# A change to a kernel

A Trainium2 kernel in Tile for eight cores. Each change is traced through the code before it is run; then its result is given, and at the end why.

## The inputs

From the reference program:

~~~python
D_MODEL = 1024
BATCH = 1
SEQ = 512
DEPTH = 1
D_SC = 512
SC_KERNEL = 3
D_POOL = 512
POOL_WINDOWS = (2, 4, 8, 16)
N_POOL_GROUPS = 4
POOL_GROUP = D_POOL // N_POOL_GROUPS
POOL_OUT_GROUP = D_MODEL // N_POOL_GROUPS
D_CONF = 512
CONF_KERNEL = 31
N_DIFF_HEADS = 4
DIFF_HEAD_DIM = 64
D_DIFF_QK = N_DIFF_HEADS * 2 * DIFF_HEAD_DIM
D_DIFF_V = N_DIFF_HEADS * 2 * DIFF_HEAD_DIM
Q_BLOCK = 128
N_BRANCHES = 4
N_IN = 3 * D_SC + D_POOL + 2 * D_CONF + 2 * D_DIFF_QK + D_DIFF_V + N_BRANCHES * D_MODEL
D_FF = 2816
FFN_KERNEL = 3
EPS = 1e-6
kernel_name = "hybrid_parallel_gated_mixers"
_first_inputs = setup_float32
_narrow_inputs = setup_float32
~~~

The reference program's inputs, by name, type and shape, before any split over the cores:

~~~text
x: bfloat16 [1, 512, 1024]
mix_norm: bfloat16 [1, 1024]
w_in: bfloat16 [1, 1024, 8704]
sc_conv: bfloat16 [1, 3, 512]
sc_out: bfloat16 [1, 512, 1024]
pool_w: bfloat16 [1, 4, 128, 256]
pool_scale: bfloat16 [1, 1024]
conf_conv: bfloat16 [1, 31, 512]
conf_conv_b: bfloat16 [1, 512]
conf_ln_g: bfloat16 [1, 512]
conf_ln_b: bfloat16 [1, 512]
conf_out: bfloat16 [1, 512, 1024]
q_norm: bfloat16 [1, 64]
k_norm: bfloat16 [1, 64]
lambda_q1: bfloat16 [1, 64]
lambda_k1: bfloat16 [1, 64]
lambda_q2: bfloat16 [1, 64]
lambda_k2: bfloat16 [1, 64]
diff_subln: bfloat16 [1, 128]
diff_out: bfloat16 [1, 512, 1024]
w_o: bfloat16 [1, 1024, 1024]
ffn_norm: bfloat16 [1, 1024]
ffn_up: bfloat16 [1, 1024, 5632]
ffn_conv: bfloat16 [1, 3, 5632]
ffn_down: bfloat16 [1, 2816, 1024]
~~~

## The kernel

This version passes the check below.

~~~python
import numpy as np
from concourse import bass, mybir
from concourse.libnrt import ArmIdentity
from concourse.kernels.custom_comms.operand import get_peer_info
BF = mybir.dt.bfloat16
FP16 = mybir.dt.float16
F32 = mybir.dt.float32
ALL = ("core_a", "core_b", "hbm")
Q4 = ("core_a", "core_b")
GROUP = [list(range(8))]
ACT = mybir.ActivationFunctionType
OP = mybir.AluOpType
EPS = 1e-6
NEG = -1e30
HALO = 32
OWN = 256
LOC = HALO + OWN
S = 512
def input_shard_spec():
    return {
        "sc_conv": (None, None, Q4),
        "sc_out": (None, None, Q4),
        "pool_w": (None, Q4, None, None),
        "pool_scale": (None, Q4),
        "conf_conv": (None, None, Q4),
        "conf_conv_b": (None, Q4),
        "conf_ln_g": (None, Q4),
        "conf_ln_b": (None, Q4),
        "conf_out": (None, None, Q4),
        "diff_out": (None, None, Q4),
        "ffn_down": (None, ALL, None),
    }
def _cores():
    return {a.logical: a.pa for a in (ArmIdentity(k, n=128) for k in range(128))}
def _bf16(a):
    import ml_dtypes
    return np.ascontiguousarray(a.astype(ml_dtypes.bfloat16))
def _masks():
    out = np.zeros((2, 128, 896), np.float32)
    row = np.arange(128)[:, None]
    for h in range(2):
        for c0, n, r0 in ((0, 384, 0), (384, 512, 128)):
            out[h, :, c0:c0 + 256] = 0.0 if h else -NEG
            out[h, :, c0 + 256:c0 + n] = np.where(np.arange(n - 256)[None] <= row + r0, 0.0, -NEG)
    return out
def _halo():
    out = np.ones((2, 96, 1), np.float32)
    out[0, 0:HALO] = 0.0
    return out
def _bands():
    out = np.zeros((8, 128, 512), np.float32)
    s = np.arange(128)[:, None]
    t = np.arange(128)[None, :]
    for g, w in enumerate((2, 4, 8, 16)):
        inside = (s <= t) & (s > t - w)
        edge = inside / np.minimum(t + 1, w) - (s == t)
        inner = inside / w - (s == t)
        before = (s - 128 > t - w) / w
        for h in range(2):
            o = out[2 * g + h]
            o[:, 0:128] = inner if h else edge
            o[:, 128:256] = inner
            o[:, 256:384] = before
            if h:
                o[0:HALO, 384:512] = before[128 - HALO:]
    return out
def kernel(tc, ins, outs):
    nc = tc.nc
    pid = nc.partition_id()
    q4 = nc.snap(pid // 2)
    half = nc.snap(pid % 2)
    E = mybir.EngineType
    with tc.sbuf_pool(name="sb", bufs=1) as pool, tc.psum_pool(name="ps", bufs=7) as psum:
        with tc.manual_schedule(engines={E.PE, E.DVE, E.Activation, E.Pool, E.SP}):
            _body(tc, nc, pool, psum, ins, outs, pid, q4, half)
def _body(tc, nc, pool, psum, ins, outs, pid, q4, half):
    def sb(shape, name, dt=BF, tag=None):
        return pool.tile(shape, dt, name=name, tag=tag or name)
    def ps():
        return psum.tile([128, 512], F32, name="ps", tag="ps")
    def psb(dt=BF):
        return psum.tile([128, 1024], dt, name="psb", tag="ps")
    mm, tr = nc.tensor.matmul, nc.tensor.transpose
    V, A, P = nc.vector, nc.scalar, nc.gpsimd
    AX = mybir.AxisListType.X
    I32 = mybir.dt.int32
    ident_d = nc.inline_tensor(_bf16(np.eye(128)), name="ident_c")
    masks_d = nc.inline_tensor(_bf16(_masks()), name="masks_c")
    bands_d = nc.inline_tensor(_bf16(_bands()), name="bands_c")
    halo_d = nc.inline_tensor(_halo(), name="halo_c")
    xw = sb([96, 3, 1024], "xw")
    ident = sb([128, 128], "ident")
    hm = sb([96, 1], "hm", F32)
    ones_bf = sb([128, 512], "ones_bf")
    V.memset(ones_bf[:, 0:128], 1.0)
    V.memset(ones_bf[:, 128:], 1.0)
    junk = sb([128, 1024], "junk")
    xin = ins["x"][0]
    nc.sync.dma_start(out=xw[:, 1, :], in_=xin[bass.ds(half * 256 + 64, 96), :])
    nc.gpsimd.dma_start(out=ident[:], in_=ident_d[:, :])
    nc.scalar.dma_start(out=xw[HALO:96, 0, :], in_=xin[bass.ds(half * 256, 64), :])
    A.activation(junk[:, 0:1], ones_bf[:, 0:1], ACT.Sqrt)
    nc.sync.dma_start(out=xw[0:HALO, 0, :], in_=xin[bass.ds(half * 224, HALO), :])
    nc.scalar.dma_start(out=xw[:, 2, :], in_=xin[bass.ds(half * 256 + 160, 96), :])
    nc.scalar.dma_start(out=hm[:], in_=halo_d[bass.ds(half, 1), :, :].rearrange("o p n -> (o p) n"))
    parB = sb([32, 128], "parB")
    V.memset(parB[:], 0.0)
    eps = sb([128, 1], "eps", F32)
    V.memset(eps[:], EPS)
    nhalf = sb([128, 2], "nhalf", F32)
    V.memset(nhalf[:], -0.5)
    qTz = sb([128, 2, 256], "qTz", FP16)
    V.memset(qTz[:], 0.0)
    parA = sb([8, 128], "parA")
    parC = sb([31, 128], "parC")
    parD = sb([10, 128], "parD")
    parK = sb([2, 128], "parK")
    fcv = sb([6, 352], "fcv")
    nc.gpsimd.dma_start(out=parC[:, :], in_=ins["conf_conv"][0])
    nc.gpsimd.dma_start(out=parA[:, :], in_=ins["mix_norm"][0].rearrange("(k p) -> k p", p=128))
    R = {n: i for i, n in enumerate(("conf_conv_b", "conf_ln_g", "conf_ln_b", "diff_subln",
                                     "lambda_q1", "lambda_k1", "lambda_q2", "lambda_k2", "sc_conv"))}
    def prow(eng, n, cols=128, c0=0, rows=1):
        src = ins[n][0] if rows > 1 else ins[n][:, :]
        return eng.dma_start(out=parB[R[n]:R[n] + rows, c0:c0 + cols], in_=src)
    for n in ("conf_conv_b", "lambda_q1", "lambda_k1", "lambda_q2", "lambda_k2"):
        prow(nc.gpsimd, n, 64 if n[0] == "l" else 128)
    chain = []
    def load(out, in_, depth=3):
        d = nc.sync.dma_start(out=out, in_=in_)
        if len(chain) >= depth:
            tc.add_manual_dep(d.ins, chain[-depth].ins.name, mybir.DependencyInfo(mybir.DependencyClass.Sync, mybir.DependencyReason.DATA), reason="pace")
        chain.append(d)
    wz_src = ins["w_in"][0][:, 0:4608].rearrange("(k p) (i q n) -> p k i q n", p=128, i=9, q=4)
    wz = sb([128, 8, 9, 128], "wz")
    slot = {"q": 0, "k": 1, "a": 2, "g": 3, "v": 4, "pool": 5, "b": 6, "c": 7, "x": 8}
    col = {"b": 0, "c": 1, "x": 2, "pool": 3, "a": 4, "g": 5, "q": 6, "k": 7, "v": 8}
    def load_z(n):
        load(out=wz[:, :, slot[n], :], in_=wz_src[:, :, col[n], bass.ds(q4, 1), :], depth=2 if n in "cxb" else 4)
    def wzt(n, k):
        return wz[:, k, slot[n], :]
    masks = sb([128, 896], "masks")
    bands = sb([128, 512], "bands")
    for n in ("q", "k", "g"):
        load_z(n)
    for d in range(2):
        nc.sync.dma_start(out=parK[0:1, 64 * d:64 * d + 64], in_=ins["q_norm"][:, :])
        nc.sync.dma_start(out=parK[1:2, 64 * d:64 * d + 64], in_=ins["k_norm"][:, :])
    for n in ("a", "v", "pool", "c"):
        load_z(n)
    nc.sync.dma_start(out=masks[:], in_=masks_d[bass.ds(half, 1), :, :].rearrange("o p n -> (o p) n"))
    load_z("x")
    load_z("b")
    wg = sb([128, 8, 4, 256], "wg")
    wg_src = ins["w_in"][0][:, 4608:8704].rearrange("(k p) (b q n) -> p k b q n", p=128, b=4, q=4)
    def load_g(b):
        for k in (0, 4):
            load(out=wg[:, k:k + 4, b, :], in_=wg_src[:, k:k + 4, b, bass.ds(q4, 1), :])
    load_g(1)
    nc.sync.dma_start(out=bands[:], in_=bands_d[bass.ds(pid, 1), :, :].rearrange("o p n -> (o p) n"))
    pw = sb([128, 256], "pw")
    nc.sync.dma_start(out=pw[:], in_=ins["pool_w"][0, 0])
    nc.sync.dma_start(out=parD[0:2, :], in_=ins["pool_scale"][0].rearrange("(a p) -> a p", p=128))
    nc.sync.dma_start(out=parD[2:10, :], in_=ins["ffn_norm"][0].rearrange("(k p) -> k p", p=128))
    fc_src = ins["ffn_conv"][0].rearrange("t (g n) -> t g n", g=2)
    wout = {}
    xo = sb([64, 1024], "xo")
    for t, (n, b) in enumerate((("sc_out", 0), ("conf_out", 2), ("diff_out", 3))):
        load_g(b)
        wout[n] = sb([128, 4, 256], n)
        load(out=wout[n][:], in_=ins[n][0].rearrange("(q p) n -> p q n", p=128))
        nc.sync.dma_start(out=fcv[2 * t:2 * t + 2, :], in_=fc_src[t, :, bass.ds(pid * 352, 352)])
    for h in range(2):
        nc.sync.dma_start(out=xo[h * 32:(h + 1) * 32, :], in_=ins["x"][0, bass.ds(pid * 32 + h * 256, 32), :])
    wo = sb([128, 8, 1024], "wo")
    wo_src = ins["w_o"][0].rearrange("(k p) n -> p k n", p=128)
    for n in range(0, 1024, 256):
        for k in (0, 4):
            load(out=wo[:, k:k + 4, n:n + 256], in_=wo_src[:, k:k + 4, n:n + 256], depth=3)
    wup = sb([128, 8, 2, 352], "wup")
    wup_src = ins["ffn_up"][0].rearrange("(k p) (g n) -> p k g n", p=128, g=2)
    FT = [(0, 128), (128, 128), (256, 96)]
    wdn = sb([128, 3, 1024], "wdn")
    def held(d, after):
        tc.add_manual_dep(d.ins, after.ins.name, mybir.DependencyInfo(mybir.DependencyClass.Sync, mybir.DependencyReason.DATA), reason="late")
    def load_wup(parts, after):
        for j, (g, k) in enumerate(parts):
            load(out=wup[:, k:k + 4, g, :], in_=wup_src[:, k:k + 4, g, bass.ds(pid * 352, 352)])
            if j == 0:
                held(chain[-1], after)
    def load_wdn(after):
        for i, (o, n) in enumerate(FT):
            load(out=wdn[0:n, i, :], in_=ins["ffn_down"][0, o:o + n, :])
            if i == 0:
                held(chain[-1], after)
    stall = sb([128, 8, 4], "stall", F32)
    gat = sb([128, 8, OWN], "gat")
    gsc = sb([128, 8, OWN], "gsc")
    gcf = sb([128, 8, OWN], "gcf")
    mrow = [sb([128, 8, 32], f"mrow{a}") for a in range(2)]
    kT = sb([128, 512], "kT", FP16)
    vpeer = sb([128, 2, 128], "vpeer")
    import contextlib
    es = contextlib.ExitStack()
    cc = es.enter_context(tc.collective(replica_groups=GROUP, shared_outs=[t[:] for t in (stall, gsc, gat, gcf, *mrow, kT, vpeer)], sems=8))
    cores = _cores()
    def to_peer(out, in_, sem):
        for arm in tc.SwitchCoreId([mybir.EngineType.Pool], n=128):
            to = get_peer_info(arm.pa, cores[arm.logical ^ 1])
            cc.remote_dma(out, in_, remote_sem=sem, pid=to.peer_pid, routing_id=to.peer_routing_id, dma_engine_mask=to.peer_dma_mask)
    REP = "R p f -> S p R f"
    def rsqrt_pool(out, ssum, mul, n):
        V.tensor_scalar(out, ssum, mul, EPS, OP.mult, OP.add)
        P.tensor_tensor(out, out, nhalf[0:out.shape[0], 0:n], OP.pow)
    warm = psum.tile([128, 512], F32, name="warm", tag="warm", bufs=1)
    def warm_up(n):
        for _ in range(n):
            mm(warm[:], ones_bf[:, 0:128], ones_bf[:], start=True, stop=True)
    warm_up(3)
    ident16 = sb([128, 128], "ident16", FP16)
    V.tensor_copy(ident16[:], ident[:])
    ppA = sb([128, 8], "ppA", F32)
    wcol = sb([128, 31], "wcol")
    parps = psb()
    tr(parps[:, 0:31], parC[:, :], ident[0:31, 0:31])
    warm_up(1)
    tr(parps[:, 32:40], parA[:, :], ident[0:8, 0:8])
    warm_up(2)
    dconv = sb([128, 31, 128], "dconv")
    def diag_pool(j0, n):
        P.affine_select(dconv[:, j0:j0 + n, :], wcol[:, j0:j0 + n].unsqueeze(2).broadcast_to([128, n, 128]),
                        pattern=[[0, n], [1, 128]], compare_op=OP.is_equal, fill=0.0, base=0, channel_multiplier=-1)
    ssum = sb([128, 6], "ssum", F32)
    rstd = sb([128, 3], "rstd", F32)
    junk2 = sb([128, 512], "junk2")
    diag = sb([96, 3, 96], "diag", FP16)
    hL = sb([128, 8, LOC], "hL", FP16)
    hps = [ps() for _ in range(7)] + [warm]
    def squares(t):
        A.activation(junk[0:96, 0:512], xw[:, t, 0:512], ACT.Square, scale=1.0 / 32, accum_out=ssum[0:96, t:t + 1])
        V.tensor_tensor_reduce(junk2[0:96, :], xw[:, t, 512:], xw[:, t, 512:], 1.0 / 1024, EPS, OP.mult, OP.add, ssum[0:96, 3 + t:4 + t])
    def root(t):
        A.activation(rstd[0:96, t:t + 1], ssum[0:96, t:t + 1], ACT.Sqrt, bias=ssum[0:96, 3 + t:4 + t])
    def scaled_identity(t):
        V.reciprocal(rstd[0:96, t:t + 1], rstd[0:96, t:t + 1])
        if t == 0:
            V.tensor_scalar(diag[:, t, :], ident[0:96, 0:96], rstd[0:96, t:t + 1], hm[:, 0:1], OP.mult, OP.mult)
        else:
            V.tensor_scalar(diag[:, t, :], ident[0:96, 0:96], rstd[0:96, t:t + 1], None, OP.mult)
    def transpose_own(t):
        for k in range(8):
            mm(hps[k][:, t * 96:(t + 1) * 96], xw[:, t, k * 128:(k + 1) * 128], diag[:, t, :], start=True, stop=True)
    squares(1)
    root(1)
    squares(0)
    V.tensor_copy(wcol[:], parps[:, 0:31])
    V.tensor_copy(ppA[:], parps[:, 32:40])
    scaled_identity(1)
    root(0)
    squares(2)
    scaled_identity(0)
    root(2)
    scaled_identity(2)
    for t in (1, 0, 2):
        transpose_own(t)
        if t == 1:
            for k in range(2):
                mm(hps[k][:, LOC:512], ones_bf[:, 0:128], ones_bf[:, 0:512 - LOC], start=True, stop=True)
    diag_pool(0, 16)
    diag_pool(16, 15)
    prow(nc.gpsimd, "sc_conv", rows=3)
    for n in ("diff_subln", "conf_ln_g", "conf_ln_b"):
        prow(nc.gpsimd, n)
    for k in range(8):
        if k % 2 == 0:
            V.tensor_scalar(hL[:, k, :], hps[k][:, 0:LOC], ppA[:, k:k + 1], None, OP.mult)
        else:
            A.activation(hL[:, k, :], hps[k][:, 0:LOC], ACT.Copy, scale=ppA[:, k:k + 1])
    kq = ps()
    for t in range(2):
        for k in range(8):
            mm(kq[:, t * 256:(t + 1) * 256], hL[:, k, HALO + t * 128:HALO + (t + 1) * 128],
               wz[:, k, 0:2, :].rearrange("p a b -> p (a b)"), start=k == 0, stop=k == 7)
    ksq = sb([128, 512], "ksq")
    kss = sb([128, 8], "kss", F32)
    krs = sb([128, 8], "krs", F32)
    A.activation(junk[:, 0:1], ones_bf[:, 0:1], ACT.Tanh)
    A.activation(ksq[:], kq[:], ACT.Square)
    V.tensor_reduce(kss[:], ksq[:].rearrange("p (t d) -> p t d", d=64), AX, OP.add)
    aps, gps = ps(), ps()
    NC_ = OWN + 30
    for k in range(8):
        mm(gps[:, 0:NC_], wzt("g", k), hL[:, k, 2:LOC], start=k == 0, stop=k == 7)
    kgps = psb()
    tr(kgps[:, 0:2], parK[:], ident[0:2, 0:2])
    for k in range(8):
        mm(aps[:, 0:NC_], wzt("a", k), hL[:, k, 2:LOC], start=k == 0, stop=k == 7)
    th = sb([128, NC_], "th")
    A.activation(th[:], gps[:, 0:NC_], ACT.Tanh, scale=0.5)
    xv = sb([128, 8], "nx", F32)
    y = sb([128, 8], "ny", F32)
    t_ = sb([128, 8], "nt", F32)
    kqn = sb([128, 512], "kqn", FP16)
    yg = sb([128, NC_], "yg")
    kgc = sb([128, 2], "kgc", F32)
    kg = sb([128, 1], "kg", F32)
    V.tensor_scalar(xv[:], kss[:], 1.0 / 64, EPS, OP.mult, OP.add)
    V.tensor_scalar(t_[:].bitcast(I32), xv[:].bitcast(I32), 1, None, OP.logical_shift_right)
    V.tensor_scalar(y[:].bitcast(I32), t_[:].bitcast(I32), -1.0, float(0x5F3759DF), OP.mult, OP.add)
    NIT = 3
    for it in range(NIT):
        V.tensor_tensor(t_[:], y[:], y[:], OP.mult)
        V.scalar_tensor_tensor(t_[:], t_[:], -0.5, xv[:], OP.mult, OP.mult)
        V.scalar_tensor_tensor(krs[:] if it == NIT - 1 else y[:], t_[:], 1.5, y[:], OP.add, OP.mult)
        if it == 1:
            V.tensor_copy(kgc[:], kgps[:, 0:2])
    V.tensor_scalar(kg[:], kgc[:, 0:1], kgc[:, 1:2], -0.125, OP.mult, OP.mult)
    V.tensor_tensor(kqn[:].rearrange("p (t d) -> p t d", d=64), kq[:].rearrange("p (t d) -> p t d", d=64),
                    krs[:].unsqueeze(2).broadcast_to([128, 8, 64]), OP.mult)
    V.scalar_tensor_tensor(yg[:], th[:], 1.0, aps[:, 0:NC_], OP.add, OP.mult)
    vz = sb([128, 2, 2, 128], "vz")
    def vz_rows(i):
        v_ = ps()
        for t in range(2):
            for k in range(8):
                mm(v_[:, t * 128:t * 128 + 128], hL[:, k, HALO + t * 128:HALO + (t + 1) * 128], wz[:, k, 4 + i, :], start=k == 0, stop=k == 7)
        A.copy(vz[:, i, :, :], v_[:, 0:256].rearrange("p (t n) -> p t n", t=2))
    vz_rows(0)
    to_peer(vpeer[:], vz[:, 0, :, :], cc.sems[6])
    vz_rows(1)
    ktp = psb(FP16)
    for i in range(4):
        tr(ktp[:, i * 128:(i + 1) * 128], kqn[:, i * 128:(i + 1) * 128], ident16[:])
    cps = ps()
    for j in range(16):
        mm(cps[:, 0:OWN], dconv[:, j, :], yg[:, j:j + OWN], start=j == 0, stop=False)
    ktv = ktp[:, 0:512].rearrange("p (t qk n) -> p t qk n", t=2, qk=2)
    V.tensor_scalar(kT[:, 256:512].rearrange("p (t n) -> p t n", t=2), ktv[:, :, 1, :], kg[:, 0:1], None, OP.mult)
    V.tensor_copy(qTz[0:64, 0, :].rearrange("p (t n) -> p t n", t=2), ktv[0:64, :, 0, :])
    V.tensor_copy(qTz[64:128, 1, :].rearrange("p (t n) -> p t n", t=2), ktv[64:128, :, 0, :])
    to_peer(kT[:, 0:256], kT[:, 256:512], cc.sems[5])
    for j in range(16, 31):
        mm(cps[:, 0:OWN], dconv[:, j, :], yg[:, j:j + OWN], start=False, stop=j == 30)
    pp = sb([128, 32], "pp", F32)
    parps = psb()
    tr(parps[:, 0:32], parB[:], ident[0:32, 0:32])
    V.tensor_copy(pp[:], parps[:, 0:32])
    def par(n, i=0, p=128):
        return pp[0:p, R[n] + i:R[n] + i + 1]
    lp = sb([64, 2], "lp")
    V.tensor_tensor(lp[:, 0:1], par("lambda_q1", p=64), par("lambda_k1", p=64), OP.mult)
    V.tensor_tensor(lp[:, 1:2], par("lambda_q2", p=64), par("lambda_k2", p=64), OP.mult)
    yc2 = sb([128, 2 * OWN], "yc2")
    A.activation(yc2[:, 0:OWN], cps[:, 0:OWN], ACT.Identity, bias=par("conf_conv_b"), scale=0.5)
    A.activation(yc2[:, OWN:], yc2[:, 0:OWN], ACT.Square)
    ccps, cxps, cbps = ps(), ps(), ps()
    def sc_mm(p_, n, lo):
        for k in range(8):
            mm(p_[:, 0:LOC - lo], wzt(n, k), hL[:, k, lo:LOC], start=k == 0, stop=k == 7)
    sc_mm(ccps, "c", 30)
    c_sb = sb([128, 258], "c_sb")
    A.copy(c_sb[:], ccps[:, 0:258])
    lps = ps()
    mm(lps[:, 0:2], ones_bf[0:64, 0:128], lp[:], start=True, stop=True)
    le = sb([128, 2], "le", F32)
    A.activation(le[:], lps[:, 0:2], ACT.Exp)
    nlam = sb([128, 1], "nlam", F32)
    V.tensor_scalar(nlam[:], le[:, 1:2], le[:, 0:1], -0.2, OP.subtract, OP.add)
    hzp = ps()
    for k in range(8):
        mm(hzp[0:HALO, 0:128], hL[:, k, 0:HALO], wzt("pool", k), start=k == 0, stop=k == 7)
    zph = sb([HALO, 128], "zph")
    A.copy(zph[:], hzp[0:HALO, 0:128])
    stp = lps
    for i in range(4):
        mm(stp[:, 4 + i:5 + i], yc2[:, i * 128:(i + 1) * 128], ones_bf[:, 0:1], start=True, stop=True)
    st = sb([128, 4], "st", F32)
    V.tensor_copy(st[:], stp[:, 4:8])
    cc.wait_inc(cc.sems[5], 16, acquire=[kT[:, 0:256]])
    cc.remote_dma_broadcast_einops(stall[:], st[:], remote_sem=cc.sems[0], repeat=REP)
    sc_mm(cxps, "x", 30)
    tiles = ((0, 384), (1, 512))
    rl = sb([128, 4], "rl", F32)
    lsum = sb([128, 4], "lsum", F32)
    nmx = sb([128, 4], "nmx", F32)
    p_t = []
    for t, nk in tiles:
        for m in range(2):
            i = t * 2 + m
            sps = ps()
            mm(sps[:, 0:nk], qTz[:, m, t * 128:(t + 1) * 128], kT[:, 0:nk], start=True, stop=True)
            ns = sb([128, nk], f"ns{i}", F32)
            V.tensor_tensor_reduce(ns[:], masks[:, t * 384:t * 384 + nk], sps[:, 0:nk], 1.0, 3.0e38, OP.add, OP.min, nmx[:, i:i + 1])
            p = sb([128, nk], f"p{i}")
            A.activation(p[:], ns[:], ACT.Exp, bias=nmx[:, i:i + 1], scale=-1.0, accum_out=lsum[:, i:i + 1])
            p_t.append(p)
    a_sb = []
    def softmax_out(t, nk):
        V.reciprocal(rl[:, 2 * t:2 * t + 2], lsum[:, 2 * t:2 * t + 2])
        a1 = sb([128, nk], f"a1{t}")
        V.tensor_scalar(a1[:], p_t[2 * t][:], rl[:, 2 * t:2 * t + 1], None, OP.mult)
        a2 = sb([128, nk], f"a2{t}")
        V.tensor_scalar(a2[:], p_t[2 * t + 1][:], rl[:, 2 * t + 1:2 * t + 2], nlam[:, 0:1], OP.mult, OP.mult)
        a = sb([128, nk], f"a{t}")
        V.tensor_tensor(a[:], a1[:], a2[:], OP.add)
        a_sb.append(a)
    softmax_out(*tiles[0])
    softmax_out(*tiles[1])
    cc.wait_inc(cc.sems[6], 16, acquire=[vpeer[:]])
    cc.wait_inc(cc.sems[0], 16, acquire=[stall[:]])
    sc_mm(cbps, "b", 32)
    tot = sb([128, 4], "tot", F32)
    V.tensor_reduce(tot[:], stall[:].rearrange("p (q h) f -> p h f q", h=2)[:, bass.ds(half, 1), :, :], AX, OP.add)
    mv = sb([128, 6], "mv", F32)
    V.tensor_scalar(mv[:, 0:2], tot[:, 0:2], 1.0 / 512, None, OP.mult)
    V.tensor_tensor(mv[:, 2:4], mv[:, 0:2], mv[:, 0:2], OP.mult)
    V.scalar_tensor_tensor(mv[:, 2:4], tot[:, 2:4], 1.0 / 512, mv[:, 2:4], OP.mult, OP.subtract)
    rsqrt_pool(mv[:, 4:6], mv[:, 2:4], 1.0, 2)
    cx = sb([128, 258], "cx")
    V.tensor_tensor(cx[:], c_sb[:], cxps[:, 0:258], OP.mult)
    sc1 = sb([128, OWN], "sc1")
    V.tensor_scalar(sc1[:], cx[:, 2:258], par("sc_conv", 2), None, OP.mult)
    V.scalar_tensor_tensor(mv[:, 2:4], mv[:, 0:2], -1.0, mv[:, 4:6], OP.mult, OP.mult)
    dg = sb([128, 4, 128], "dg")
    for i in range(2):
        V.tensor_scalar(dg[:, i, :], ident[:], mv[:, 4 + i:5 + i], None, OP.mult)
        V.tensor_scalar(dg[:, 2 + i, :], ident[:], mv[:, 2 + i:3 + i], None, OP.mult)
    V.scalar_tensor_tensor(sc1[:], cx[:, 1:257], par("sc_conv", 1), sc1[:], OP.mult, OP.add)
    V.scalar_tensor_tensor(sc1[:], cx[:, 0:256], par("sc_conv", 0), sc1[:], OP.mult, OP.add)
    usc = sb([128, OWN], "usc")
    V.tensor_tensor(usc[:], sc1[:], cbps[:, 0:OWN], OP.mult)
    cc.remote_dma_broadcast_einops(gsc[:], usc[:], remote_sem=cc.sems[1], repeat=REP)
    sg = sb([128, 1], "sg", F32)
    V.tensor_scalar(sg[:], par("diff_subln"), 0.8, None, OP.mult)
    hgb = sb([128, 2], "hgb", F32)
    V.tensor_scalar(hgb[:], pp[:, R["conf_ln_g"]:R["conf_ln_g"] + 2], 0.5, None, OP.mult)
    def gate_mm(b, cols=(0, 1), gp=None):
        gp = gp or ps()
        for a in cols:
            for k in range(8):
                mm(gp[:, a * 256:(a + 1) * 256], wg[:, k, b, a * 128:(a + 1) * 128], hL[:, k, HALO:], start=k == 0, stop=k == 7)
        return gp
    tg = {}
    def gate_act(b, gp):
        t = sb([128, S], f"gt{b}")
        A.activation(t[:], gp[:], ACT.Tanh, scale=0.5)
        tg[b] = t
    g1 = gate_mm(1)
    gate_act(1, g1)
    atps = []
    g0 = None
    for t, nk in tiles:
        atp = psb()
        for j in range(nk // 128):
            tr(atp[:, j * 128:(j + 1) * 128], a_sb[t][:, j * 128:(j + 1) * 128], ident[:])
        atps.append(atp)
        g0 = gate_mm(0, (t,), g0)
    aT = []
    for t, nk in tiles:
        at = sb([128, nk], f"aT{t}")
        A.copy(at[:], atps[t][:, 0:nk])
        aT.append(at)
    ops = ps()
    for t, nk in tiles:
        for j in range(nk // 128):
            mm(ops[:, t * 128:(t + 1) * 128], aT[t][:, j * 128:(j + 1) * 128], vpeer[:, j, :] if j < 2 else vz[:, 0, j - 2, :], start=j == 0, stop=j == nk // 128 - 1)
    mps = ps()
    mm(mps[:], ones_bf[:, 0:128], dg[:].rearrange("p a b -> p (a b)"), start=True, stop=True)
    oss = sb([128, 2], "oss", F32)
    ors = sb([128, 2], "ors", F32)
    ojk = sb([128, 128], "ojk")
    for t in range(2):
        A.activation(ojk[:], ops[:, t * 128:(t + 1) * 128], ACT.Square, accum_out=oss[:, t:t + 1])
    gate_act(0, g0)
    rsqrt_pool(ors[:], oss[:], 1.0 / 128, 2)
    ycn = sb([128, OWN], "ycn")
    V.tensor_tensor(ycn[:], yc2[:, 0:OWN], mps[:, 0:OWN], OP.mult)
    V.tensor_tensor(ycn[:], ycn[:], mps[:, OWN:], OP.add)
    on = sb([128, 2, 128], "on")
    for t in range(2):
        V.tensor_scalar(on[:, t, :], ops[:, t * 128:(t + 1) * 128], ors[:, t:t + 1], None, OP.mult)
    yt = sb([128, OWN], "yt")
    A.activation(yt[:], ycn[:], ACT.Tanh, bias=hgb[:, 1:2], scale=hgb[:, 0:1])
    ya = sb([128, OWN], "ya")
    V.tensor_scalar(ya[:], ycn[:], hgb[:, 0:1], hgb[:, 1:2], OP.mult, OP.add)
    ucf = sb([128, OWN], "ucf")
    V.scalar_tensor_tensor(ucf[:], yt[:], 1.0, ya[:], OP.add, OP.mult)
    cc.remote_dma_broadcast_einops(gcf[:], ucf[:], remote_sem=cc.sems[3], repeat=REP)
    pps = ps()
    mm(pps[:, 0:128], vz[:, 1, 0, :], bands[:, 0:128], start=True, stop=False)
    mm(pps[:, 0:128], zph[:], bands[0:HALO, 384:512], start=False, stop=True)
    mm(pps[:, 128:256], vz[:, 1, 1, :], bands[:, 128:256], start=True, stop=False)
    mm(pps[:, 128:256], vz[:, 1, 0, :], bands[:, 256:384], start=False, stop=True)
    g2 = gate_mm(2)
    gate_act(2, g2)
    upl = sb([128, OWN], "upl")
    A.copy(upl[:], pps[:, 0:256])
    g3 = gate_mm(3, (0,))
    otp = psb()
    for t in range(2):
        tr(otp[:, t * 128:(t + 1) * 128], on[:, t, :], ident[:])
    gate_mm(3, (1,), g3)
    uat = sb([128, OWN], "uat")
    uat_i = A.activation(uat[:], otp[:, 0:OWN], ACT.Copy, scale=sg[:, 0:1])
    load_wup(((0, 0), (1, 0)), uat_i)
    gate_act(3, g3)
    cc.remote_dma_broadcast_einops(gat[:], uat[:], remote_sem=cc.sems[2], repeat=REP)
    for i, g in ((3, gcf), (1, gsc), (2, gat)):
        cc.wait_inc(cc.sems[i], 16, acquire=[g[:]])
    ppD = sb([128, 16], "ppD", F32)
    fcw = sb([128, 3, 8], "fcw", F32)
    V.memset(fcw[:], 0.0)
    parps = psb()
    tr(parps[:, 0:10], parD[:], ident[0:10, 0:10])
    for i, (o, n) in enumerate(FT):
        tr(parps[0:n, 16 + i * 8:16 + i * 8 + 6], fcv[:, o:o + n], ident[0:6, 0:6])
    V.tensor_copy(ppD[:, 0:10], parps[:, 0:10])
    merged = sb([128, S], "merged")
    yps = ps()
    tpl = sb([128, S], "tpl")
    for a in range(2):
        mm(yps[:, a * 256:(a + 1) * 256], pw[:, a * 128:(a + 1) * 128], upl[:], start=True, stop=True)
        V.tensor_scalar(tpl[:, a * 256:(a + 1) * 256], tg[1][:, a * 256:(a + 1) * 256], 1.0, ppD[:, a:a + 1], OP.add, OP.mult)
    V.tensor_tensor(merged[:], tpl[:], yps[:], OP.mult)
    xTo = sb([128, 512], "xTo")
    xtp = psb()
    for k in range(8):
        tr(xtp[:, k * 64:(k + 1) * 64], xo[:, k * 128:(k + 1) * 128], ident[0:64, 0:64])
    A.copy(xTo[:], xtp[:, 0:512])
    A.activation(junk[:, 0:1], ones_bf[:, 0:1], ACT.Sqrt)
    for b, n, g in ((2, "conf_out", gcf), (0, "sc_out", gsc), (3, "diff_out", gat)):
        yps = ps()
        for a in range(2):
            for k in range(4):
                mm(yps[:, a * 256:(a + 1) * 256], wout[n][:, k, a * 128:(a + 1) * 128], g[:, bass.ds(half + 2 * k, 1), :].rearrange("p o f -> p (o f)"), start=k == 0, stop=k == 3)
        m = sb([128, S], f"mb{b}")
        for c in ((0, 512),) if b != 3 else ((0, 256), (256, 512)):
            c = slice(*c)
            V.scalar_tensor_tensor(m[:, c], tg[b][:, c], 1.0, yps[:, c], OP.add, OP.mult)
            merged_i = V.tensor_tensor(merged[:, c], merged[:, c], m[:, c], OP.add)
            if b == 3:
                a = c.start // 256
                cc.remote_dma_broadcast_einops(mrow[a][:], merged[:, c], remote_sem=cc.sems[4 + 3 * a], rearrange="R p (S f) -> S p R f")
    load_wup(((0, 4), (1, 4)), merged_i)
    warm_up(8)
    for a in range(2):
        cc.wait_inc(cc.sems[4 + 3 * a], 16, acquire=[mrow[a][:]])
    es.close()
    V.tensor_copy(fcw[:, 0:2, 0:6], parps[:, 16:32].rearrange("p (a b) -> p a b", b=8)[:, :, 0:6])
    V.tensor_copy(fcw[0:96, 2, 0:6], parps[0:96, 32:38])
    fch = sb([128, 3, 8], "fch", F32)
    V.tensor_scalar(fch[:], fcw[:], 0.5, None, OP.mult)
    x1 = sb([128, 512], "x1")
    x1s = sb([128, 512], "x1s")
    x1g = [sb([128, 8, 32], f"x1g{h}") for h in range(2)]
    rbo = sb([128, 64], "rbo")
    std = sb([128, 64], "std", F32)
    rball = sb([128, 512], "rball")
    h2T = [sb([128, 8, 256], f"h2T{h}", tag=("hL", "dconv")[h]) for h in range(2)]
    def by_half(t, h):
        return t.rearrange("p (k h f) -> p h k f", h=2, f=32)[:, h]
    with tc.collective(replica_groups=GROUP, shared_outs=[t[:] for t in h2T] + [rball[:]], sems=3) as cc:
        sps = ps()
        part = [[ps(), ps()] for _ in range(2)]
        xr = sb([128, 512], "xr", F32)
        def wo_mm(i, a):
            for n in range(4):
                for k in range(4):
                    mm(part[i][a][:, n * 64:(n + 1) * 64], wo[:, 2 * k + a, (4 * i + n) * 128:(4 * i + n + 1) * 128], mrow[a][:, 2 * k:2 * k + 2, :], start=k == 0, stop=k == 3)
        for i in range(2):
            wo_mm(i, 0)
            c = slice(i * 256, i * 256 + 256)
            V.scalar_tensor_tensor(xr[:, c], part[i][0][:, 0:256], 0.5, xTo[:, c], OP.mult, OP.add)
        for i in range(2):
            wo_mm(i, 1)
        for h in range(2):
            for i in range(2):
                c = slice(i * 256, i * 256 + 256)
                V.scalar_tensor_tensor(by_half(x1[:, c], h), by_half(part[i][1][:, 0:256], h), 0.5, by_half(xr[:, c], h), OP.mult, OP.add)
            A.activation(by_half(x1s[:], h), by_half(x1[:], h), ACT.Square)
            V.tensor_tensor(x1g[h][:], by_half(x1[:], h), ppD[:, 2:10].unsqueeze(2).broadcast_to([128, 8, 32]), OP.mult)
            if h == 0:
                cc.remote_dma_broadcast_einops(h2T[0][:], x1g[0][:], remote_sem=cc.sems[0], repeat="R p k f -> S p k (R f)")
        warm_up(2)
        for n in range(8):
            mm(sps[:, 0:64], ones_bf[:, 0:128], x1s[:, n * 64:(n + 1) * 64], start=n == 0, stop=n == 7)
        A.activation(std[:], sps[:, 0:64], ACT.Sqrt, bias=eps[:, 0:1], scale=1.0 / 1024)
        A.activation(junk[:, 0:1], ones_bf[:, 0:1], ACT.Tanh)
        with nc.allow_low_precision(reason="the root is in float32, only the factor is rounded to bf16"):
            rbo_i = V.reciprocal(rbo[:], std[:])
        cc.remote_dma_broadcast_einops(rball[:], rbo[:], remote_sem=cc.sems[2], repeat="R p f -> S p (R f)")
        cc.remote_dma_broadcast_einops(h2T[1][:], x1g[1][:], remote_sem=cc.sems[1], repeat="R p k f -> S p k (R f)")
        load_wdn(rbo_i)
        for t, m in ((h2T[0], 0), (rball, 2), (h2T[1], 1)):
            cc.wait_inc(cc.sems[m], 16, acquire=[t[:]])
    warm_up(10)
    late = sb([128, 9, 1024], "late", tag="wz")
    h2r = [[late[:, k // 4, (k % 4) * 256:(k % 4) * 256 + 256] if h == 0 else late[:, 2 + k // 4, (k % 4) * 256:(k % 4) * 256 + 256] for k in range(8)] for h in range(2)]
    rc = [[sb([128, 8, 4, 32], f"rc{h}{p}") for p in range(2)] for h in range(2)]
    res = [sb([32, 8, 1024], f"res{h}", tag=("wg", "wo")[h]) for h in range(2)]
    es = contextlib.ExitStack()
    cc = es.enter_context(tc.collective(replica_groups=GROUP, shared_outs=[t[:] for t in rc[0] + rc[1] + res], sems=6))
    def norm_rows(h):
        for k in range(8):
            eng = V if h == 0 or k > 5 else P
            eng.tensor_tensor(h2r[h][k].rearrange("p (r f) -> p r f", r=8), h2T[h][:, k, :].rearrange("p (r f) -> p r f", r=8),
                              rball[:].rearrange("p (r h f) -> p h r f", r=8, h=2)[:, h], OP.mult)
    act = [sb([128, 3, 256], f"act{h}") for h in range(2)]
    u_sb = [sb([128, 2, 514], f"u{i}") for i in range(3)]
    for i in range(3):
        V.memset(u_sb[i][:, :, 0:2], 0.0)
    norm_rows(0)
    norm_rows(1)
    def up_mm(i, h):
        o, n = FT[i]
        if (i, h) == (0, 0):
            u = [ps(), ps()]
            for k in range(8):
                for g in range(2):
                    mm(u[g][0:n, 0:256], wup[:, k, g, o:o + n], h2r[h][k], start=k == 0, stop=k == 7)
            return [u[0][0:n, 0:256], u[1][0:n, 0:256]]
        u = ps()
        for g in range(2):
            for k in range(8):
                mm(u[0:n, g * 256:(g + 1) * 256], wup[:, k, g, o:o + n], h2r[h][k], start=k == 0, stop=k == 7)
        return [u[0:n, 0:256], u[0:n, 256:512]]
    tiles_ = {}
    def taps(i, h, ups, before):
        n = FT[i][1]
        lo, hi = h * 256, h * 256 + 256
        u = u_sb[i]
        cv = [sb([128, 256], f"c{i}{g}{h}", tag=f"c{i}{g}") for g in range(2)]
        e = sb([128, 256], f"e{i}{h}", tag=f"e{i}")
        cw = (fch, fcw)
        def first(g):
            A.copy(u[0:n, g, 2 + lo:2 + hi], ups[g])
            A.activation(cv[g][0:n, :], ups[g], ACT.Copy, scale=cw[g][0:n, i, 4 + g:5 + g])
        def tap(g, d):
            V.scalar_tensor_tensor(cv[g][0:n, :], u[0:n, g, d + lo:d + hi], cw[g][0:n, i, 2 * d + g:2 * d + g + 1], cv[g][0:n, :], OP.mult, OP.add)
        first(0)
        if before:
            gate_a(*before)
        first(1)
        A.activation(e[0:n, :], u[0:n, 1, lo:hi], ACT.Copy, scale=fcw[0:n, i, 1:2])
        if (i, h) == (2, 1):
            gate_b(*before)
            tap(0, 1)
            tap(0, 0)
            P.tensor_tensor(cv[1][0:n, :], cv[1][0:n, :], e[0:n, :], OP.add)
            e2 = sb([128, 256], "e2")
            A.activation(e2[0:n, :], u[0:n, 1, 1 + lo:1 + hi], ACT.Copy, scale=fcw[0:n, i, 3:4])
            P.tensor_tensor(cv[1][0:n, :], cv[1][0:n, :], e2[0:n, :], OP.add)
        else:
            tap(0, 1)
            if before:
                gate_b(*before)
            tap(0, 0)
            tap(1, 1)
            V.tensor_tensor(cv[1][0:n, :], cv[1][0:n, :], e[0:n, :], OP.add)
        tiles_[i, h] = cv
    def gate_a(i, h):
        n = FT[i][1]
        t = sb([128, 256], f"ft{i}{h}", tag=f"ft{i}")
        A.activation(t[0:n, :], tiles_[i, h][0][0:n, :], ACT.Tanh)
        tiles_[i, h].append(t)
    def gate_b(i, h):
        n = FT[i][1]
        c0, c1, t = tiles_[i, h]
        V.scalar_tensor_tensor(t[0:n, :], t[0:n, :], 1.0, c0[0:n, :], OP.add, OP.mult)
        (V if (i, h) == (2, 1) else P).tensor_tensor(act[h][0:n, i, :], t[0:n, :], c1[0:n, :], OP.mult)
    dn = [[late[:, 4 + 2 * h + p, :].rearrange("p (a n) -> p a n", a=4) for p in range(2)] for h in range(2)]
    def down_mm(h, p):
        dps = []
        for b in range(2):
            dp = ps()
            for a in range(2):
                n8 = p * 4 + b * 2 + a
                for i, (o, n) in enumerate(FT):
                    mm(dp[:, a * 256:(a + 1) * 256], wdn[0:n, i, n8 * 128:(n8 + 1) * 128], act[h][0:n, i, :], start=i == 0, stop=i == 2)
            dps.append(dp)
        return dps
    def down_send(h, p, dps):
        for b in range(2):
            o = dn[h][p][:, 2 * b:2 * b + 2, :].rearrange("p a n -> p (a n)")
            if b == 0:
                A.copy(o, dps[b][:])
            else:
                V.tensor_copy(o, dps[b][:])
        cc.remote_dma_broadcast_einops(rc[h][p][:], dn[h][p], remote_sem=cc.sems[2 * h + p], rearrange="R p a (S f) -> S p R a f")
    order = [(i, h) for h in range(2) for i in range(3)]
    for j, (i, h) in enumerate(order):
        taps(i, h, up_mm(i, h), order[j - 1] if j else None)
    gate_a(2, 1)
    gate_b(2, 1)
    out_v = outs[0][0].rearrange("(h r f) n -> h f r n", h=2, r=8)
    fo = [sb([32, 1024], f"fo{h}") for h in range(2)]
    def part_sum(h, p):
        cc.wait_inc(cc.sems[2 * h + p], 16, acquire=[rc[h][p][:]])
        op = ps()
        mm(op[:, 0:128], ident[:], x1[:].rearrange("p (k h f) -> p h k f", k=8, h=2)[:, h, 4 * p:4 * p + 4, :], start=True, stop=False)
        for r in range(8):
            mm(op[:, 0:128], ident[:], rc[h][p][:, r, :, :], start=False, stop=r == 7)
        o = sb([128, 128], f"os{h}{p}")
        V.tensor_copy(o[:], op[:, 0:128])
        return o
    def part_rows(h, p, o):
        rp = psb()
        for a in range(4):
            tr(rp[0:32, a * 128:(a + 1) * 128], o[:, a * 32:(a + 1) * 32], ident[:])
        if p == 0:
            A.copy(fo[h][:, 0:512], rp[0:32, 0:512])
        else:
            V.tensor_copy(fo[h][:, 512:1024], rp[0:32, 0:512])
    def send_rows(h):
        cc.remote_dma_broadcast_einops(res[h][:], fo[h][:], remote_sem=cc.sems[4 + h], repeat="R p f -> S p R f")
    def store(h):
        cc.wait_inc(cc.sems[4 + h], 16, acquire=[res[h][:]])
        for b in range(2):
            eng = nc.sync if b == 0 else nc.scalar
            eng.dma_start(out=out_v[h][:, 4 * b:4 * b + 4, :], in_=res[h][:, 4 * b:4 * b + 4, :])
    down_send(0, 0, down_mm(0, 0))
    down_send(0, 1, down_mm(0, 1))
    down_send(1, 0, down_mm(1, 0))
    down_send(1, 1, down_mm(1, 1))
    o0 = [part_sum(0, p) for p in range(2)]
    for p in range(2):
        part_rows(0, p, o0[p])
    send_rows(0)
    warm_up(2)
    o1 = [part_sum(1, p) for p in range(2)]
    for p in range(2):
        part_rows(1, p, o1[p])
    send_rows(1)
    for h in range(2):
        store(h)
    es.close()
~~~

## The check

Each version is built for the chip and then run in the instruction-level simulator with its race detector on. The run must end, and the outputs must be finite and agree with the reference within bounds. A version can fail by a data race, a semaphore race, a deadlock, NaN or inf, wrong values, a read of memory that it has not written, or a refusal by the build. The simulator fills memory that was never written with NaN and refuses most reads of bytes that still belong to an earlier tile. Tile gives a tile its slot at its first write; tiles of one tag take their slots in the order in which the code first writes them, while other ready work may be reordered; a deadlock over slots is found when the kernel is built. The race detector takes semaphore waits and drains, with what follows from them, as order. Queue order serves between TensorE's matmuls and transposes, except in the row-tile case below; on another engine it does not order a compute instruction's write after an earlier compute instruction's read, whatever the distance. It also counts as data races, when nothing orders them, two engines on one PSUM bank and 32-partition quadrant, reads included; two matmuls from different row tiles of one tiling mode into one bank and quadrant; and two Pool instructions in which different Q7 cores both read or both write the same 16 partitions, the cores being counted from each operand's start partition. A wait on an engine's compute instruction covers its earlier compute instructions. Most reads of SBUF or PSUM bytes last written under another tensor's name are refused, padding included.

## Change 1, to the kernel above

~~~diff
--- before.py
+++ after.py
@@ -194,9 +194,9 @@
             if i == 0:
                 held(chain[-1], after)
     stall = sb([128, 8, 4], "stall", F32)
-    gat = sb([128, 8, OWN], "gat")
-    gsc = sb([128, 8, OWN], "gsc")
-    gcf = sb([128, 8, OWN], "gcf")
+    gat = sb([128, 4, OWN], "gat")
+    gsc = sb([128, 4, OWN], "gsc")
+    gcf = sb([128, 4, OWN], "gcf")
     mrow = [sb([128, 8, 32], f"mrow{a}") for a in range(2)]
     kT = sb([128, 512], "kT", FP16)
     vpeer = sb([128, 2, 128], "vpeer")
@@ -208,6 +208,20 @@
         for arm in tc.SwitchCoreId([mybir.EngineType.Pool], n=128):
             to = get_peer_info(arm.pa, cores[arm.logical ^ 1])
             cc.remote_dma(out, in_, remote_sem=sem, pid=to.peer_pid, routing_id=to.peer_routing_id, dma_engine_mask=to.peer_dma_mask)
+    def to_row_half(g, sem):
+        for arm in tc.SwitchCoreId([mybir.EngineType.Pool], n=128):
+            q = arm.logical % 8 // 2
+            to = [get_peer_info(arm.pa, cores[arm.logical ^ x]) for x in (2, 4, 6)]
+            free, masks_ = 0xFFFF, [0, 0, 0]
+            for i, n in ((1, 4), (2, 4), (0, 8)):
+                for b in range(16):
+                    if n and (to[i].peer_dma_mask & free) >> b & 1:
+                        masks_[i] |= 1 << b
+                        free &= ~(1 << b)
+                        n -= 1
+                assert n == 0
+            cc.remote_dma_fused([bass.RemoteDMATransfer(dma_engine_mask=m, srcs=[g[:, q, :]], dsts=[bass.Dst(g[:, q, :], rid=t.peer_routing_id, pnc=t.peer_pid, write_sem=sem.sem)])
+                                 for t, m in zip(to, masks_)])
     REP = "R p f -> S p R f"
     def rsqrt_pool(out, ssum, mul, n):
         V.tensor_scalar(out, ssum, mul, EPS, OP.mult, OP.add)
@@ -264,7 +278,7 @@
     for t in (1, 0, 2):
         transpose_own(t)
         if t == 1:
-            for k in range(2):
+            for k in range(3):
                 mm(hps[k][:, LOC:512], ones_bf[:, 0:128], ones_bf[:, 0:512 - LOC], start=True, stop=True)
     diag_pool(0, 16)
     diag_pool(16, 15)
@@ -353,6 +367,8 @@
     yc2 = sb([128, 2 * OWN], "yc2")
     A.activation(yc2[:, 0:OWN], cps[:, 0:OWN], ACT.Identity, bias=par("conf_conv_b"), scale=0.5)
     A.activation(yc2[:, OWN:], yc2[:, 0:OWN], ACT.Square)
+    def own(g):
+        return g[:, bass.ds(q4, 1), :].rearrange("p o f -> p (o f)")
     ccps, cxps, cbps = ps(), ps(), ps()
     def sc_mm(p_, n, lo):
         for k in range(8):
@@ -427,9 +443,8 @@
         V.tensor_scalar(dg[:, 2 + i, :], ident[:], mv[:, 2 + i:3 + i], None, OP.mult)
     V.scalar_tensor_tensor(sc1[:], cx[:, 1:257], par("sc_conv", 1), sc1[:], OP.mult, OP.add)
     V.scalar_tensor_tensor(sc1[:], cx[:, 0:256], par("sc_conv", 0), sc1[:], OP.mult, OP.add)
-    usc = sb([128, OWN], "usc")
-    V.tensor_tensor(usc[:], sc1[:], cbps[:, 0:OWN], OP.mult)
-    cc.remote_dma_broadcast_einops(gsc[:], usc[:], remote_sem=cc.sems[1], repeat=REP)
+    V.tensor_tensor(own(gsc), sc1[:], cbps[:, 0:OWN], OP.mult)
+    to_row_half(gsc, cc.sems[1])
     sg = sb([128, 1], "sg", F32)
     V.tensor_scalar(sg[:], par("diff_subln"), 0.8, None, OP.mult)
     hgb = sb([128, 2], "hgb", F32)
@@ -483,9 +498,8 @@
     A.activation(yt[:], ycn[:], ACT.Tanh, bias=hgb[:, 1:2], scale=hgb[:, 0:1])
     ya = sb([128, OWN], "ya")
     V.tensor_scalar(ya[:], ycn[:], hgb[:, 0:1], hgb[:, 1:2], OP.mult, OP.add)
-    ucf = sb([128, OWN], "ucf")
-    V.scalar_tensor_tensor(ucf[:], yt[:], 1.0, ya[:], OP.add, OP.mult)
-    cc.remote_dma_broadcast_einops(gcf[:], ucf[:], remote_sem=cc.sems[3], repeat=REP)
+    V.scalar_tensor_tensor(own(gcf), yt[:], 1.0, ya[:], OP.add, OP.mult)
+    to_row_half(gcf, cc.sems[3])
     pps = ps()
     mm(pps[:, 0:128], vz[:, 1, 0, :], bands[:, 0:128], start=True, stop=False)
     mm(pps[:, 0:128], zph[:], bands[0:HALO, 384:512], start=False, stop=True)
@@ -500,11 +514,10 @@
     for t in range(2):
         tr(otp[:, t * 128:(t + 1) * 128], on[:, t, :], ident[:])
     gate_mm(3, (1,), g3)
-    uat = sb([128, OWN], "uat")
-    uat_i = A.activation(uat[:], otp[:, 0:OWN], ACT.Copy, scale=sg[:, 0:1])
+    uat_i = A.activation(own(gat), otp[:, 0:OWN], ACT.Copy, scale=sg[:, 0:1])
     load_wup(((0, 0), (1, 0)), uat_i)
     gate_act(3, g3)
-    cc.remote_dma_broadcast_einops(gat[:], uat[:], remote_sem=cc.sems[2], repeat=REP)
+    to_row_half(gat, cc.sems[2])
     for i, g in ((3, gcf), (1, gsc), (2, gat)):
         cc.wait_inc(cc.sems[i], 16, acquire=[g[:]])
     ppD = sb([128, 16], "ppD", F32)
@@ -532,7 +545,7 @@
         yps = ps()
         for a in range(2):
             for k in range(4):
-                mm(yps[:, a * 256:(a + 1) * 256], wout[n][:, k, a * 128:(a + 1) * 128], g[:, bass.ds(half + 2 * k, 1), :].rearrange("p o f -> p (o f)"), start=k == 0, stop=k == 3)
+                mm(yps[:, a * 256:(a + 1) * 256], wout[n][:, k, a * 128:(a + 1) * 128], g[:, k, :], start=k == 0, stop=k == 3)
         m = sb([128, S], f"mb{b}")
         for c in ((0, 512),) if b != 3 else ((0, 256), (256, 512)):
             c = slice(*c)
@@ -712,9 +725,17 @@
         else:
             V.tensor_copy(fo[h][:, 512:1024], rp[0:32, 0:512])
     def send_rows(h):
-        cc.remote_dma_broadcast_einops(res[h][:], fo[h][:], remote_sem=cc.sems[4 + h], repeat="R p f -> S p R f")
+        for arm in tc.SwitchCoreId([mybir.EngineType.Pool], n=128):
+            r = arm.logical % 8
+            to = get_peer_info(arm.pa, cores[arm.logical - r])
+            m = to.peer_dma_mask
+            while m.bit_count() > 8:
+                m &= m - 1
+            cc.remote_dma(res[h][:, r, :], fo[h][:], remote_sem=cc.sems[4 + h], pid=to.peer_pid, routing_id=to.peer_routing_id, dma_engine_mask=m)
     def store(h):
-        cc.wait_inc(cc.sems[4 + h], 16, acquire=[res[h][:]])
+        for arm in tc.SwitchCoreId([mybir.EngineType.Pool], n=128):
+            if arm.logical % 8 == 0:
+                cc.wait_inc(cc.sems[4 + h], 64, acquire=[res[h][:]])
         for b in range(2):
             eng = nc.sync if b == 0 else nc.scalar
             eng.dma_start(out=out_v[h][:, 4 * b:4 * b + 4, :], in_=res[h][:, 4 * b:4 * b + 4, :])
~~~

### Trace

1. The hunks in order.
 - `gat`, `gsc` and `gcf` shrink from 8 to 4 slots of OWN = 256 bf16: 4096 to 2048 bytes per partition each.
 - `to_row_half(g, sem)` is new: a Pool `SwitchCoreId` with one fused remote DMA to three peers.
 - The filler loop runs over three banks of `hps`, not two.
 - `own(g)` is new: a view of slot q4.
 - `usc`, `ucf` and `uat` go; V, V and A write `own(gsc)`, `own(gcf)` and `own(gat)`, followed by `to_row_half` on sems 1, 3 and 2.
 - The branch matmuls read `g[:, k, :]`.
 - `send_rows` sends `fo[h]` to one core, slot r of `res[h]`.
 - `store` waits for 64 on sems 4 + h, only in the arms with `arm.logical % 8 == 0`.

2. Is the smaller layout addressed consistently? The old read took slot `half + 2*k` of eight, the sender with q = k and the same half. A sender now writes slot q4 = pid // 2 locally and `g[:, q, :]` remotely, with `q = arm.logical % 8 // 2`. For logical 0, q = 0 and the peers are 2, 4, 6. For logical 3, q = 1 and the peers are 1, 7, 5. For logical 7, q = 3 and the peers are 5, 3, 1. All keep the low bit, so the half stays, and each receiver gets its three other q slots. The matmul reads k = 0..3, all four filled. The values match the old ones.

3. Do sems 1, 2 and 3 reach exactly 16? The loop `((1, 4), (2, 4), (0, 8))` gives x = 4 four engines, x = 6 four and x = 2 eight. XOR is symmetric, so a core receives 8 from its x = 2 peer, 4 from x = 4 and 4 from x = 6. With one increment for each engine, 16 is the whole total and no subset of two senders meets it. The `assert n == 0` depends on `peer_dma_mask` values that are not printed. The count itself agrees with the wait of 16.

4. Does the local write to `own(g)` collide with arriving remote writes? V writes slot q4 only; the peers write the other three slots. The bytes are disjoint. The fused DMA reads slot q after the V or A write, an ordinary dependency on the same tile. The Pool wait with `acquire=[g[:]]` comes after that send on Pool, and PE reads after it. PE thus follows both the local write, through the send's wait, and the remote ones, through the count. Nothing later writes these tiles, whose tags are their own.

5. Are the new operands legal? `own(gsc)` is bf16 in SBUF, [128, 256], with a register offset in a free dim; dim 0 steps one row. The inputs `sc1` in SBUF and `cbps` in PSUM give V one PSUM input, within the Trainium skill's limit of one tensor input from PSUM. `yt` and `ya` are both in SBUF from partition 0, so the quadrants agree. A reads `otp` in PSUM and writes SBUF, which is ordinary.

6. Does the third filler harm `hps[2]`? It writes columns 288 to 511 after transposing tile t = 1 into columns 96 to 191 with `start=True, stop=True`. The Trainium skill's PSUM page says that such a first matmul clears bits over the bank and not data. The later writes at columns 0 to 95 and 192 to 287 also use `start=True`, so they overwrite and add nothing stale. V reads `hps[k][:, 0:LOC]` only, columns 0 to 287. `hps[7]` is `warm` and is not touched. No harm follows.

7. The sending side of the last exchange. `r = arm.logical % 8` and the target is `cores[arm.logical - r]`: logical 0 for every core of the first group. Core 0 sends to itself, slot 0; core 3 to slot 3 of core 0; core 7 to slot 7 of core 0. `while m.bit_count() > 8` trims to eight engines. If each mask has at least eight, eight senders times 8 gives 64, which equals the wait, so core 0 is complete only when all have landed. The mask for a core to itself is not printed. Sems 4 and 5 are separate, one per half, so the halves do not mix. Core 0 has a sound wait.

8. What happens to `res` on cores 1 to 7? The old line was `cc.remote_dma_broadcast_einops(res[h][:], fo[h][:], ...)`, which filled all eight slots on every core. That was the only writer of `res[h]`. The new sends name a destination on core 0 alone. No instruction of any core writes `res[0]` or `res[1]` on cores 1 to 7.

9. Do those cores read it? In `store`, the condition `if arm.logical % 8 == 0:` covers only `cc.wait_inc(...)`. The loop after it, `eng.dma_start(out=out_v[h][:, 4 * b:4 * b + 4, :], in_=res[h][:, 4 * b:4 * b + 4, :])`, stands outside the switch, so every core issues two DMAs per half from `res[h]`. Core 5, h = 0, b = 0 reads partitions 0 to 31, slots 0 to 3 of `res[0]`, which its own program never filled and no peer filled.

10. Which bytes stand there? `res = [sb([32, 8, 1024], f"res{h}", tag=("wg", "wo")[h]) ...]`. `res0` takes the slot of `wg`, 8 × 4 × 256 bf16 = 16384 bytes per partition; `res1` the slot of `wo`, 8 × 1024 bf16 = 16384. Both sizes equal that of `res`, 8 × 1024 × 2 = 16384. On cores 1 to 7 those bytes were last written as `wg` by `load_g` and as `wo` by the `w_o` loads. A read through the name `res0` therefore meets bytes last written under another tensor's name.

11. Could the acquire close this? `acquire=[res[h][:]]` is an ordering claim made inside the arm for core 0; it moves no bytes. Listing `res` in `shared_outs` gives it its slot, but writes nothing either. No memset of `res` is printed. The question stays open on no core but core 0.

12. Could another failure come earlier? On cores 1 to 7 there is no wait on sems 4 and 5, so those cores cannot hang on them; core 0's 64 is supplied before any core's store is needed. The PE reads of `wg` and `wo` end well before, and no race has to precede the read. If the read were allowed, cores 1 to 7 would store weights in their outputs, which would be wrong values, but the refusal comes first. How the `outs` of the eight cores are compared is not printed; it does not alter the read.

13. Weighing. The row-half exchange closes at every index and count. The certain fault is the unconditional store from `res[h]` on seven cores that received nothing, present on every schedule. The expected first failure is the simulator refusing the source read of `res0` (or `res1`) on a core other than 0, whose bytes belong to `wg` or `wo`. Only an unseen marking of `shared_outs` as written would let it through.

Verdict before the run: it reads memory that it has not written, or goes out of bounds (chance of passing: 13 in 100).

### Result

The version read memory that it had not written, or went out of bounds.

~~~text
concourse.bass_interp.WorkerFailure: Worker process crashed during simulation: 2 (exit code 1), 3 (exit code 1), 5 (exit code 1), 6 (exit code 1), 7 (exit code 1), 8 (exit code 1)
Worker 2 raised RuntimeError: Attempt to read data for sbuf tensor res0_1593 (id: 131) accessed memory that's potentially conflicting with
- wg_192 (line 78, id: 23)
(The other workers' errors are in this exception's `raised`, and on stderr.)
~~~

## Trying a fix

Steps 8 to 10 found it: worker 2 reads `res0_1593`, whose bytes conflict with `wg_192`, the tag's earlier tile. The unconditional `eng.dma_start` in `store` set it off. The repair moves both stores of each half, so also those from `res1`, into the arm that waits.

~~~diff
--- before.py
+++ after.py
@@ -734,10 +734,10 @@
             cc.remote_dma(res[h][:, r, :], fo[h][:], remote_sem=cc.sems[4 + h], pid=to.peer_pid, routing_id=to.peer_routing_id, dma_engine_mask=m)
     def store(h):
-        for arm in tc.SwitchCoreId([mybir.EngineType.Pool], n=128):
+        for arm in tc.SwitchCoreId([mybir.EngineType.Pool, mybir.EngineType.SP, mybir.EngineType.Activation], n=128):
             if arm.logical % 8 == 0:
                 cc.wait_inc(cc.sems[4 + h], 64, acquire=[res[h][:]])
-        for b in range(2):
-            eng = nc.sync if b == 0 else nc.scalar
-            eng.dma_start(out=out_v[h][:, 4 * b:4 * b + 4, :], in_=res[h][:, 4 * b:4 * b + 4, :])
+                for b in range(2):
+                    eng = nc.sync if b == 0 else nc.scalar
+                    eng.dma_start(out=out_v[h][:, 4 * b:4 * b + 4, :], in_=res[h][:, 4 * b:4 * b + 4, :])
     down_send(0, 0, down_mm(0, 0))
     down_send(0, 1, down_mm(0, 1))
~~~

Only core 0 receives the eight row blocks, and now only it reads them, behind its own count of 64. The other seven cores no longer touch `res[h]`. The switch now spans SP and Activation as well, which the build has to accept with DMAs inside an arm. The larger risk is the comparison: those seven cores leave their outputs unwritten, which passes only if the result is taken from core 0. The printed text does not settle that. Chance of passing: 57 in 100.

The patched version passed the check.

The run confirms that the switch over three engines builds and that the check does not need stores from the other seven cores; it was not run on a chip. The patch cures the fault: both stores of each half now run only where the rows arrive, and the send to one core stays. Given up are the seven cores' stores, whose source nobody had filled.

## Why change 1 failed

The rule that decides the case is the check's refusal of bytes last written under another tensor's name. In this kernel a `wait_inc` executes nothing and moves no bytes, so guarding it alone limits no read.

In the kernel before the change the broadcast filled all eight slots on every core, and that protected the same stores.

The name check is the simulator's. Without it, cores 1 to 7 would store what `wg` and `wo` left in those slots in their `outs`. The check passes without those stores, but whether anything else uses those outputs is not printed, so harm is unclear (not run).

The trace in hindsight. The verdict before the run was right, and steps 8 to 10 decided it.

Step 4 is false in "The Pool wait with `acquire=[g[:]]` comes after that send on Pool": that `wait_inc` executes nothing. PE's own reads wait for the count, and for the local write by Tile's tracking.

Step 12 is false in "there is no wait on sems 4 and 5": the store after the join waits for the largest count, 64, to which the join pads the other arms. Step 12's conclusion that core 0's 64 is supplied before any core's store is needed does not rest on that and stands.

Step 11's "open on no core but core 0" is reversed: core 0 is the filled one.

Steps 3 and 7 rested on unprinted masks. The patched version, which keeps those sends, shows that the counts of 16 and 64 are met in the simulator. It also answers the forecast's open point: the check passes with no stores from the other seven cores.

To carry over. When a broadcast becomes a send to one core, check that each later read of the destination is limited to that core or that something else fills those bytes on the cores that still read them; limiting only the declaration of the semaphore count leaves the reads running everywhere.
